# A change to a kernel

A Trainium2 kernel in raw Bass. Each change is traced through the code before it is run; then its result is given, and at the end why.

## The inputs

From the reference program:

~~~python
D_MODEL = 1024
BATCH = 1
SEQ = 1024
DEPTH = 2
GRID_W = 64
HEAD_DIM = 64
BLOCK = 128
A_HEADS = 8
A_KV = 2
B_HEADS = 8
B_KV = 2
WINDOW = 128
C_HEADS = 16
NA_ROWS = 8
NA_COLS = 16
MEM_LEN = 256
M_HEADS = 4
M_HEAD_DIM = 128
MEM_W = M_HEADS * M_HEAD_DIM
REL_BUCKETS = 32
REL_MAX_DIST = 128
ROPE_THETA = 10000.0
EPS = 1e-6
MIX_EVEN = A_HEADS * HEAD_DIM + B_HEADS * HEAD_DIM + MEM_W
MIX_ODD = C_HEADS * HEAD_DIM + MEM_W
SPLIT_EVEN = [A_HEADS * HEAD_DIM, A_KV * HEAD_DIM, A_KV * HEAD_DIM,
              B_HEADS * HEAD_DIM, B_KV * HEAD_DIM, B_KV * HEAD_DIM,
              MEM_W, MIX_EVEN]
SPLIT_ODD = [C_HEADS * HEAD_DIM, C_HEADS * HEAD_DIM, C_HEADS * HEAD_DIM,
             MEM_W, MIX_ODD]
IN_EVEN = sum(SPLIT_EVEN)
IN_ODD = sum(SPLIT_ODD)
N_EVEN = (DEPTH + 1) // 2
N_ODD = DEPTH // 2
DEPTH_2 = 1
N_MIXERS = 4
POOL_WINDOWS = (2, 4, 8, 16)
POOL_GROUP = D_MODEL // len(POOL_WINDOWS)
S5_GROUP = 16
S5_GROUPS = D_MODEL // S5_GROUP
S5_STATE = 64
def setup_inputs(seed=0):
    out = dict(first_inputs(seed))
    for name, value in second_inputs(seed + 1).items():
        if name != "x":
            out[name + "_2"] = value
    return out
def setup_inputs(seed=0):
    import zlib
    import numpy as np
    out = dict(_drawn_inputs(seed))
    spreads = {}
    factors = {'norm_gain': 5.195,
     'mem_norm_gain': 8.0,
     'q_norm_a': 8.0,
     'k_norm_a': 8.0,
     'sink_b': 8.0,
     'rel_bias': 3.097,
     'norm_mix_g_2': 4.008,
     'norm_ffn_g_2': 4.763,
     'pool_b_2': 6.988,
     'ffn_conv_b_2': 8.0}
    for name, (base, spread) in spreads.items():
        noise = np.random.default_rng([zlib.crc32(name.encode()), seed]).standard_normal(out[name].shape)
        drawn = base * np.exp(spread * noise) if base else spread * noise
        out[name] = __import__('jax').numpy.asarray(drawn.astype(out[name].dtype))
    for name, factor in factors.items():
        out[name] = (out[name] * factor).astype(out[name].dtype)
    return out
~~~

## The kernel

This version passes the check below. Parts that the changes do not touch are left out, as marked.

~~~python
import math
from contextlib import ExitStack
import numpy as np
import concourse.bass as bass
from concourse import mybir
F = mybir.dt.float32
R = mybir.dt.float32r
ALU = mybir.AluOpType
ACT = mybir.ActivationFunctionType
AX = mybir.AxisListType
S = 1024
DM = 1024
MEM = 256
# ... lines 14 to 16 left out
HT_TILES = HID // 128
C_G0, C_G1, C_MEMG, C_FING, C_MIXG, C_FFNG, C_POOLB, C_POOLS = (8 * i for i in range(8))
C_CB = 64
C_CW = C_CB + 2 * HT_TILES
NCOL = C_CW + 3 * 2 * HT_TILES
NRAW, NSPL = 3, 6
MEM_UNITS, MEM_RAW = 32, 7
B_S, B_PT, B_O, B_X = 2, 4, 6, 7
# ... lines 25 to 35 left out
        self.sem, self.n = sem, 0
    def add(self, k=1):
        self.n += k
        return self.n
# ... lines 40 to 42 left out
    def wait_ge(self, signal, value):
        if value > self.met.get(id(signal), 0):
            self.met[id(signal)] = value
            self.e.wait_ge(signal.sem, value)
class Half:
    def __init__(self, first, tiles, n, width, bank, last, rhs, kind, to):
        self.first, self.tiles, self.n, self.width, self.bank = first, tiles, n, width, bank
        self.last, self.rhs, self.kind, self.to = last, rhs, kind, to
        self.k0 = [sum(tiles[:j]) for j in range(len(tiles))]
        self.no = self.ea = self.ed = self.va = self.vd = self.vt = self.vp = 0
class Norm:
    def __init__(self, src, n, stat, base, bank, second=None):
        self.src, self.n, self.stat, self.base, self.bank, self.second = src, n, stat, base, bank, second
# ... lines 56 to 58 left out
        self.nd, self.nh, self.lo = [0] * 8, [0] * 8, [0] * 8
        self.col = self.ring = self.dst = None
        self.before = []
class Chunk:
    def __init__(self, no, layer, i, kind, j, q_slot, kv_slot, keys, wants, slots, wide, bias, sink):
        self.no, self.layer, self.i, self.kind, self.j = no, layer, i, kind, j
        self.q_slot, self.kv_slot, self.keys, self.wants = q_slot, kv_slot, keys, wants
        self.n_slots, self.cols = slots
        self.wide, self.bias, self.sink = wide, bias, sink
        self.mem, self.grid = kind == "m", kind == "c"
        self.sg = 1 if self.grid and i % 2 == 0 else 0
        self.nh = 1 if self.mem else 2
        self.gate = [0, 0]
# ... lines 72 to 75 left out
        self.c, self.pp, self.h, self.x, self.t, self.no = c, pp, h, x, 2 * pp + x, no
# ... lines 77 to 80 left out
        self.slot = 0
# ... lines 82 to 85 left out
        both = [k for k in self.span[0] if k in self.span[1]]
# ... lines 87 to 100 left out
        self.c, self.pp, self.no, self.fin, self.yc, self.pv, self.rec = c, pp, no, fin, yc, pv, rec
# ... lines 102 to 105 left out
        self.hi, self.xb, self.lo = pa + 1, pa + 2, pp + 1
# ... lines 107 to 117 left out
        self.kind, self.at, self.group, self.unit, self.x = kind, at, group, unit, x
# ... lines 119 to 123 left out
        self.quad, self.i, self.no = quad, i, no
        self.first = i in (0, 1, 3)
        u, x = quad.unit % 2, quad.x
        self.bank = (Y_BANKS[u][x], X_BANKS[x], Y_BANKS[u][x], Z_BANKS[x], Y_BANKS[u][x], Z_BANKS[x], Y_BANKS[u][x])[i]
# ... lines 128 to 132 left out
def build(nc, d):
    ctx = ExitStack()
    with ctx:
        def sb(name, shape, dt=F):
            return ctx.enter_context(nc.sbuf_tensor(name, shape, dt))
        def signal(name):
            return Signal(ctx.enter_context(nc.semaphore(name)))
# ... lines 140 to 151 left out
        EO = sb("EO", [128, 3200])
        ID = sb("ID", [128, 128])
        ON = sb("ON", [128, 1])
        MH = sb("MH", [128, 1])
        COL = sb("COL", [128, NCOL])
# ... lines 157 to 159 left out
        SK = sb("SK", [128, 8])
        PCT = sb("PCT", [128, 4, 16])
        SS = sb("SS", [128, 16])
        SM = sb("SM", [128, 16])
# ... lines 164 to 167 left out
        PS = ctx.enter_context(nc.psum_tensor("PS", [128, 8, 512], F))
# ... lines 169 to 171 left out
        COS = EO[:, 0:512].rearrange("p (t f) -> p t f", t=8)
        SIN = EO[:, 512:1024].rearrange("p (t f) -> p t f", t=8)
        RA, RBUF = EO[:, 1024:1536], EO[:, 1536:2048]
        MX = EO[:, 0:2048].rearrange("p (c n) -> p c n", c=8)
        BT = [EO[:, 768 * i:768 * i + 768] for i in range(4)]
        SGB = [SG[:, :], X[:, 3, :]]
# ... lines 178 to 184 stand in the diff
        HSET = [EO[:, 2 * PW * i:2 * PW * i + PW] for i in range(2)]
        DSET = [EO[:, 2 * PW * i + PW:2 * PW * i + PW + 512] for i in range(2)]
        HBUF = [PY[:, 1024:1536], PY[:, 1536:2048], SG[:, 0:512], SG[:, 512:1024]]
# ... lines 188 to 216 left out
        def q_at(slot, part, a=0, b=S):
            o = slot * 2048 + part * 1024
            return QKV[:, o + a:o + b]
        def k_at(slot, x, part, a=0, b=S):
            o = 4096 + slot * 6144 + 2048 * x + 1024 * part
            return QKV[:, o + a:o + b]
# ... lines 223 to 233 left out
        def mem_at(part, c):
            return QKV[:, 2048 * part + 256 * c:2048 * part + 256 * c + 256]
        def p_at(c, slot, a, b):
            if c.cols * (slot + 1) > 3072:
                return EO[:, 2048 + a:2048 + b]
            return PY[:, c.cols * slot + a:c.cols * slot + b]
# ... lines 240 to 245 stand in the diff
        d_y = [signal(f"d_y{i}") for i in range(2)]
        d_ys = [signal(f"d_ys{i}") for i in range(7)]
        d_bt = [signal(f"d_bt{i}") for i in range(4)]
        d_keep = signal("d_keep")
        d_bias, d_tab, d_out, d_mkv = (signal(n) for n in ("d_bias", "d_tab", "d_out", "d_mkv"))
        s_init = signal("s_init")
        s_whi, s_wlop, s_wlov, s_wused = (signal(n) for n in ("s_whi", "s_wlop", "s_wlov", "s_wused"))
        s_mm, s_ea, s_ed, s_flip, s_rs, s_rp = (signal(n) for n in ("s_mm", "s_ea", "s_ed", "s_flip", "s_rs", "s_rp"))
# ... lines 254 to 256 left out
        s_sq, s_acc, s_sums, s_var, s_pow, s_bcast = (signal(n) for n in ("s_sq", "s_acc", "s_sums", "s_var", "s_pow", "s_bcast"))
        s_nd, s_nh, s_nlp, s_nlv = (signal(n) for n in ("s_nd", "s_nh", "s_nlp", "s_nlv"))
# ... lines 259 to 272 left out
        def put(*step):
            steps.append(step)
# ... lines 275 to 289 left out
        def load_next():
            v = at["load"]
            put("load", v)
            raw_at.append(d_raw[raw_slot(v)].add(16 * len(units[v](raw_slot(v)))))
            at["load"] += 1
# ... lines 295 to 311 left out
        def ahead(i):
            while at["split"] < min(i + NSPL - 1 + (4 if at["deep"] else 0), len(subs)):
                no = at["split"]
                split_place(no)
                u = subs[no][0]
                while at["load"] <= min(u + (MEM_RAW if at["load"] < MEM_UNITS else NRAW) - 1, len(units) - 1):
                    load_next()
                s_whi.add()
                if no < at["both"]:
                    on = s_wlov if no % (2 if no < 2 * MEM_UNITS else 3) else s_wlop
                else:
                    on = s_wlov if at["second"] and no >= at["second"] and no % 4 == 3 else s_wlop
                half_lo.append((on, on.add()))
                put("split", no)
                at["split"] += 1
# ... lines 327 to 348 left out
        def products(h):
            for j in range(len(h.tiles)):
                if h.last:
                    ahead(h.first + j)
                elif j == 0:
                    ahead(h.first)
                if j == len(h.tiles) - 1:
                    h.no = s_mm.add()
                if h.last:
                    used[h.first + j] = (s_mm, h.no) if j == len(h.tiles) - 1 else (s_wused, s_wused.add())
# ... lines 359 to 365 stand in the diff
        f1, rope_end = {"after": (s_flip, 0)}, [0, 0]
        gate_busy, held_by = {}, {}
        sg_free, yo_free = {}, []
        slot_free = {"Q0": (s_score, 0), "Q1": (s_score, 0), "Q3": (s_score, 0), "KV0": (s_pv, 0), "KV1": (s_pv, 0)}
        def leave(h):
            if h.kind == "gate":
                flush_late()
                gate_busy[h.to[0].sg, h.n] = True
# ... lines 374 to 379 stand in the diff
                at["f1"] = h.to[0] if h.kind == "v" else True
            h.ea, h.ed = s_ea.n, s_ed.n
            s_ea.add(a)
            s_ed.add(v)
            if h.kind in ("v", "rope"):
                h.f1 = f1["after"]
            if h.kind == "vg":
                h.f1 = fg_after[h.n]
            h.slot_free = slot_free.get(h.to[1]) if len(h.to) > 1 else None
            if h.kind == "x":
                h.x_back = xt[h.to[0]]
            if h.kind == "gate":
                h.sg = sg_free.get((h.to[0].sg, h.n))
            put("leave", h)
            if h.kind in ("hl", "q", "qg", "mv"):
                ready[h.to[0]] = [(s_ed, s_ed.n)]
            if h.kind == "gate":
                h.to[0].gate[h.n] = s_ed.n
# ... lines 398 to 403 stand in the diff
                grid_v[h.to[0], h.n] = h
                return None
            if h.kind in ("v", "vg"):
                return flip_v(h)
            if h.kind == "rope":
                return rope(h)
            return None
# ... lines 411 to 436 left out
        def rope(h):
# ... lines 438 to 492 left out
        def pump(steps=True):
            if at["gen"] is None:
                if at["task"] >= len(tasks):
                    if deferred:
                        step_deferred()
                        return True
                    return False
                at["gen"], at["piece"] = tasks[at["task"]][1](), 0
            at["piece"] += 1
            if next(at["gen"], "end") == "end":
                done[tasks[at["task"]][0]] = True
                at["task"] += 1
                at["gen"], at["piece"] = None, 0
            if steps:
                step_deferred()
            return True
# ... lines 509 to 511 left out
        def run_dense():
            while pump():
                pass
        def run_upto(n, wants=()):
            at["one"] = False
            while at["task"] < n:
# ... lines 518 to 523 stand in the diff
            nh = width // w
            def half(n):
                h = Half(first, tiles, n, w, at["bank"] % 2, n == nh - 1 or only is not None, rhs, kind, to)
                if rhs[0] == "y":
# ... lines 528 to 533 stand in the diff
            def gen():
                for n in range(nh):
                    yield from half(n)
                    if n < nh - 1:
# ... lines 538 to 547 left out
        def flush_acc():
            while held:
                put("acc", *held.pop(0))
        def square(nm, c, need):
            flush_acc()
            for j in range(1 if nm.second is None else 2):
                if c == 0:
                    put("square", nm, c, j, need, None, (s_turn, s_turn.n), (s_sums, s_sums.n))
                    nm.acc[j] = (s_sq, s_sq.add())
                    continue
                i = at["ys"] % 3
                at["ys"] += 1
                put("square", nm, c, j, need, i, ys_after[i], nm.acc[j])
                held.append((nm, j, i, s_sq.add(), nm.acc[j]))
                nm.acc[j] = ys_after[i] = (s_acc, s_acc.add())
# ... lines 563 to 579 left out
        def norm_split(nm, col, dst, ring, before, need):
            nm.col, nm.dst, nm.ring, nm.before = col, dst, ring, before
            for c in range(9):
                if c < 8:
                    nm.nd[c] = s_nd.add()
                    put("nscale", nm, c, need[c])
                if c:
                    nm.nh[c - 1] = s_nh.add()
                    put("nsplit", nm, c - 1)
                if c > 1:
                    low_part(nm, c - 2)
                if c:
                    yield
            low_part(nm, 7)
# ... lines 594 to 598 left out
        def ht_half(n):
            return lambda part, c: HT[:, part, c, 512 * n:512 * n + 512]
# ... lines 601 to 758 left out
        def gate_held():
            name, _, pieces = tasks[at["task"]]
# ... lines 761 to 785 left out
        def chunk_loop(layer, q_task, beside, rows, w_in, gate0, w_out, chunk_of, steps_of, env):
# ... lines 787 to 829 left out
            end = len(tasks)
# ... lines 831 to 924 left out
        def even_layer(env):
# ... lines 926 to 962 left out
            def chunk_of(i):
# ... lines 964 to 969 left out
                def keys(t):
                    lo, hi = max(t - 1, 0), min(t + 2, 8)
# ... lines 972 to 1036 left out
        mem_norm = Norm(lambda c: MX[:, c, :], MEM, SM, 0, B_O)
        for layer in (0, 1):
            w = d["w_mem"][layer]
            for h in range(4):
                c0 = [(128 * h, 128)]
                proj(f"mk{layer}{h}", [w_cols(w, 0, 4, c0), w_cols(w, 4, 4, c0)], "hl", (f"mk{layer}", None, layer, 1.0, h), ("mem", 0), MEM)
            for g in range(2):
                c0 = [(512 + 256 * g, 256)]
                proj(f"mv{layer}{g}", [w_cols(w, k, 2, c0) for k in (0, 2, 4, 6)], "mv", (f"mv{layer}", None, layer, g), ("memT", 0), 512)
        assert len(units) == MEM_UNITS
# ... lines 1047 to 1064 stand in the diff
        ffn = [Norm(half_of(n), 512, (SN, SM)[n], 512 * n, B_S + n) for n in (0, 1)]
        h_norms = [x_norm, l1]
        def first_norm():
            yield
            yield
            for c in range(8):
                square(x_norm[0], c, xt[c])
                yield
            def first_half():
                yield
# ... lines 1075 to 1081 stand in the diff
                yield
                square(x_norm[1], c, xt[c])
                yield
            flush_acc()
            for _ in split:
# ... lines 1087 to 1176 left out
        def turn_sums():
            for k in range(4):
# ... lines 1179 to 1183 left out
                def parts(src, b, need, k=k):
                    yield
                    yield
                    hi = (s_ta, s_ta.add())
# ... lines 1188 to 1350 left out
        for no, p in enumerate(run):
# ... lines 1352 to 1567 left out
        def split_hidden(g, b, i, no):
            r, landed = u_landed[g, b, i]
            hi = (s_uh, s_uh.add())
# ... lines 1571 to 1578 left out
        def odd_tail():
# ... lines 1580 to 1596 left out
            while pump():
# ... lines 1598 to 1600 left out
                elif at["task"] >= len(tasks) - 4:
                    for _ in other:
                        pass
                    start_products()
        mem_tasks = len(tasks)
        env0.update(last=even_last, tail=even_tail)
# ... lines 1607 to 1613 stand in the diff
        mem_end = (ready["mk1"][0], ready["mv1"][0], s_mm.n)
        slot_free["Q0"] = slot_free["Q1"] = slot_free["Q3"] = (s_mm, s_mm.n)
        slot_free["KV1"] = (d_mkv, 32)
        d_mkv.add(32)
        put("mem keep", mem_end)
        put("tables")
        for _ in even:
# ... lines 1621 to 1626 left out
        for _ in odd:
# ... lines 1628 to 1631 left out
        for i, (u, _, _) in enumerate(subs):
# ... lines 1633 to 1644 left out
        def tensor_program(e):
            w = Waits(e)
            until = {b: (s_mm, 0) for b in range(8)}
# ... lines 1648 to 1653 left out
                w.wait_ge(*half_lo[i])
                return ws(i, 0, 256), ws(i, 1, 256)
            def flip(src, bank):
# ... lines 1657 to 1663 stand in the diff
                    wh, wl = weights(h.first + j)
                    end = j == len(h.tiles) - 1
                    if j == 0:
                        w.wait_ge(*until[h.bank])
                    a = 512 * h.n
                    for k in range(h.tiles[j]):
                        c = h.rhs[1] * (h.rhs[0] == "y") + h.k0[j] + k
                        if h.rhs[0] == "memT":
                            w.wait_ge(*mem_norm.lo[c])
# ... lines 1673 to 1677 left out
                        if h.rhs[0] == "mem":
                            w.wait_ge(*mem_norm.lo[c])
# ... lines 1680 to 1688 left out
                    if end:
                        m.then_inc(s_mm.sem, 1)
# ... lines 1691 to 1693 left out
                elif kind == "flip v":
                    h, i, _, _, vd, _ = of
                    src = F1 if h.kind == "v" else FG[h.n]
                    w.wait_ge(s_ea, h.ea + OPS[h.kind][0])
# ... lines 1698 to 1714 left out
                elif kind == "score":
# ... lines 1716 to 1720 left out
                    for i, b in enumerate(s.banks):
                        w.wait_ge(*until[b])
                        out = PS[:, b, 0:s.cut]
                        if c.mem:
                            m0 = 256 * c.j
# ... lines 1726 to 1787 left out
                elif kind == "finish":
                    f, = of
                    w.wait_ge(s_rec, f.rec)
                    w.wait_ge(*until[B_X])
# ... lines 1792 to 1797 left out
                elif kind == "sums":
# ... lines 1799 to 1803 left out
                    w.wait_ge(*until[B_X])
# ... lines 1805 to 1808 left out
                    m.then_inc(s_sums.sem, 1)
                    until[B_X] = (s_var, nm.var2 + 1 if both else nm.var)
                elif kind == "bcast":
                    nm, = of
                    both = nm.second is not None
                    if both:
# ... lines 1815 to 1825 stand in the diff
                elif kind == "pool mm":
                    n, g, o, u, bank, px = of
                    (h0, l0), (h1, l1_) = weights(u), weights(u + 1)
                    for k in (0, 1):
                        w.wait_ge(s_pp, blocks[n, 2 * g + k].lo)
                    w.wait_ge(*until[bank])
                    cols, sl = slice(128 * o, 128 * o + 128), slice(512 * n, 512 * n + 512)
                    three(PS[:, bank, :], h0[:, cols], l0[:, cols], HT[:, 0, 2 * g, sl], HT[:, 1, 2 * g, sl], True, False)
                    three(PS[:, bank, :], h1[:, cols], l1_[:, cols], HT[:, 0, 2 * g + 1, sl], HT[:, 1, 2 * g + 1, sl], False, True).then_inc(s_pm.sem, 1)
                    until[bank] = (s_px, px)
                elif kind == "ffn mm":
                    p, n, j = of
                    wh, wl = weights(p.first + j)
                    end = j == len(p.tiles) - 1
                    if j == 0:
                        w.wait_ge(*until[p.bank])
# ... lines 1842 to 1852 left out
                elif kind == "product":
# ... lines 1854 to 1857 left out
                    w.wait_ge(*until[p.bank])
# ... lines 1859 to 1868 left out
        def scalar_program(e):
            w = Waits(e)
            def act(out, in_, func=ACT.Copy, **more):
                return e.activation(out, in_, func, **more)
            def key_high(h, x):
                hi = k_at(h.to[2], x, 0, 512 * h.n, 512 * h.n + 512)
                scale = s8 if h.kind == "kg" else 1.0
                for y in (x, 1 - x):
                    act(hi[HALF[y], :], PS[HALF[x], h.bank, :], scale=scale).then_inc(s_ea.sem, 1)
            w.wait_ge(s_init, 1)
            act(YB[:, 0:1], ON[:, :], ACT.Square)
            for kind, *of in steps:
# ... lines 1881 to 1887 stand in the diff
                    elif ws_at[i] >= NSPL:
                        w.wait_ge(s_pv, at["deep"][1])
                    act(ws(i, 0, n), RAW[raw_slot(u)][:, o:o + n]).then_inc(s_whi.sem, 1)
                elif kind == "leave":
# ... lines 1892 to 1894 left out
                    ps = PS[:, h.bank, 0:h.width]
                    a, b = 512 * h.n, 512 * h.n + 512
                    w.wait_ge(s_mm, h.no)
                    if h.kind == "vg":
# ... lines 1899 to 1901 left out
                        act(to[:, 0:4:3], ps.rearrange("p (r w c) -> p w r c", w=2, c=32)).then_inc(s_ea.sem, 1)
# ... lines 1903 to 1905 left out
                    if h.kind in ("v", "rope"):
                        w.wait_ge(*h.f1)
                        act(F1[:, 0:h.width], ps).then_inc(s_ea.sem, 1)
                        continue
                    if h.kind == "gate":
# ... lines 1911 to 1914 left out
                        act(SGB[h.to[0].sg][:, a:b], ps, ACT.Tanh, scale=0.5).then_inc(s_ea.sem, 1)
                        continue
                    if h.slot_free is not None:
                        w.wait_ge(*h.slot_free)
# ... lines 1919 to 1928 stand in the diff
                        for x in (0, 1):
                            act(q_at(slot, x, a, b)[HALF[x], :], ps[HALF[x], :], scale=s8).then_inc(s_ea.sem, 1)
                    elif h.kind == "qg":
                        for x in (0, 1):
                            act(by_tiles(q_at(slot, x, a, b))[HALF[x]], of_rows(ps)[HALF[x]], scale=1.0).then_inc(s_ea.sem, 1)
# ... lines 1934 to 1937 left out
                elif kind == "flip v":
                    h, i, vt, _, _, free = of
# ... lines 1940 to 1942 left out
                    src, hi, _ = v_parts(h, i)
                    act(hi, src, scale=1.0).then_inc(s_ea.sem, 1)
# ... lines 1945 to 1949 left out
                elif kind == "rope 4":
# ... lines 1951 to 1954 left out
                    if h.to[3] == "q":
                        for x in (0, 1):
                            act(q_at(slot, x, a, b)[HALF[x], :], PS[HALF[x], h.turned, :], scale=s8).then_inc(s_ea.sem, 1)
                    else:
                        for y in (0, 1):
                            act(k_at(slot, 0, 0, a, b)[HALF[y], :], PS[HALF[0], h.turned, :], scale=1.0).then_inc(s_ea.sem, 1)
# ... lines 1961 to 1964 left out
                elif kind == "exp":
# ... lines 1966 to 1969 left out
                    if s.c.bias is None:
                        w.wait_ge(s_turn, s.turned)
                        if s.fresh:
                            w.wait_ge(s_sums, s.fresh)
# ... lines 1974 to 1977 left out
                    if s.c.sink is not None:
                        k = s.c.sink[s.h]
                        act(st[:, 3:4], SK[:, k:k + 1], ACT.Exp, bias=st[:, 1:2]).then_inc(s_sink.sem, 1)
                elif kind == "turn":
# ... lines 1982 to 1986 left out
                    act(PT[:, pb, 0, 0:n], PS[:, B_PT + pb, 0:n], scale=1.0).then_inc(s_pth.sem, 1)
                elif kind == "finish":
                    f, = of
                    if not f.c.mem:
                        w.wait_ge(s_pv, f.pv)
                        w.wait_ge(s_fin, f.fin)
                        for x in (0, 1):
                            act(YB[HALF[x], :], PS[HALF[1 - x], B_O, 256 * x:256 * x + 256]).then_inc(s_yc.sem, 1)
                elif kind == "square":
                    nm, c, j, need, i, after, prev = of
                    scale = 1.0 if j == 0 else COL[:, nm.second + c:nm.second + c + 1]
                    w.wait_ge(*need)
                    if after is not None:
                        w.wait_ge(*after)
                    if c == 0:
                        w.wait_ge(*prev)
                        a = 1024 * j + nm.base
# ... lines 2004 to 2009 stand in the diff
                    act(nm.dst(0, c), nm.ring[c % len(nm.ring)][:, 0:nm.n]).then_inc(s_nh.sem, 1)
                elif kind == "y back":
# ... lines 2012 to 2031 left out
                elif kind == "half leave":
                    p, n = of
                    ps, T = PS[:, p.bank, :], HBUF[p.buf]
# ... lines 2035 to 2038 left out
                    if n == 0:
                        act(TAIL[:, p.at, :], ps[:, 510:512]).then_inc(s_fa.sem, 1)
                    act(T, ps, ACT.Identity, bias=COL[:, C_CB + col:C_CB + col + 1],
                        scale=COL[:, C_CW + 4 * HT_TILES + col:C_CW + 4 * HT_TILES + col + 1]).then_inc(s_fa.sem, 1)
# ... lines 2043 to 2073 left out
                elif kind == "centre":
# ... lines 2075 to 2077 left out
                    act(t, X[:, c, :], ACT.Identity, bias=COL[:, C_CB + col:C_CB + col + 1],
                        scale=COL[:, C_CW + 4 * HT_TILES + col:C_CW + 4 * HT_TILES + col + 1]).then_inc(s_ga.sem, 1)
# ... lines 2080 to 2083 left out
                elif kind == "u split":
                    src, landed, b, k, no, _, _ = of
                    w.wait_ge(*landed)
                    w.wait_ge(s_gm, no)
                    act(moving(b, 0, k), src).then_inc(s_uh.sem, 1)
# ... lines 2089 to 2095 stand in the diff
                for x in (0, 1):
                    dst = q_at(slot, x, a, b)
                    w.wait_ge(s_ea, ea + x + 1)
                    take(dst[HALF[1 - x], :], ps[HALF[x], :], dst[HALF[x], :], s8).then_inc(s_ed.sem, 1)
            def put_grid_q(ps, slot, a, b, ea):
                for x in (0, 1):
                    dst = by_tiles(q_at(slot, x, a, b))
                    w.wait_ge(s_ea, ea + x + 1)
                    take(dst[HALF[1 - x]], of_rows(ps)[HALF[x]], dst[HALF[x]]).then_inc(s_ed.sem, 1)
            def key_low(h, ps, x, ea):
                hi, lo = (k_at(h.to[2], x, part, 512 * h.n, 512 * h.n + 512) for part in (0, 1))
                w.wait_ge(s_ea, ea)
                for y in (x, 1 - x):
                    take(lo[HALF[y], :], ps[HALF[x], :], hi[HALF[x], :], s8 if h.kind == "kg" else 1.0).then_inc(s_ed.sem, 1)
            e.memset(ON[:, :], 1.0).then_inc(s_init.sem, 1)
            e.memset(MH[:, :], -0.5).then_inc(s_init.sem, 1)
            for kind, *of in steps:
# ... lines 2113 to 2120 left out
                elif kind == "leave":
                    h, = of
                    ps = PS[:, h.bank, 0:h.width]
# ... lines 2124 to 2127 left out
                    if h.kind == "x":
                        xs = X[:, h.to[0], a:b]
                        w.wait_ge(s_mm, h.no)
                        w.wait_ge(*h.x_back)
                        e.tensor_tensor(xs, xs, ps, ALU.add).then_inc(s_ed.sem, 1)
                    elif h.kind == "gate":
                        sl = SGB[h.to[0].sg][:, a:b]
                        w.wait_ge(s_ea, h.ea + 1)
# ... lines 2136 to 2147 stand in the diff
                    elif h.kind == "q":
                        put_q(ps, slot, a, b, h.ea)
                    elif h.kind == "qg":
                        put_grid_q(ps, slot, a, b, h.ea)
# ... lines 2152 to 2156 left out
                elif kind == "flip v":
                    h, i, _, va, _, _ = of
                    src, hi, lo = v_parts(h, i)
                    w.wait_ge(s_ea, va)
                    take(lo, src, hi).then_inc(s_ed.sem, 1)
                elif kind == "rope 1":
# ... lines 2163 to 2166 left out
                    e.tensor_scalar(SS[:, 0:8], SS[:, 0:8], 1.0 / 64, EPS, ALU.mult, ALU.add).then_inc(s_ed.sem, 1)
                elif kind == "rope 3":
# ... lines 2169 to 2172 left out
                    e.tensor_tensor(a3, a3, SS[:, 8:16].unsqueeze(2).to_broadcast([128, 8, 64]), ALU.mult).then_inc(s_ed.sem, 1)
# ... lines 2174 to 2233 left out
                elif kind == "finish":
# ... lines 2235 to 2249 left out
                    if c.mem:
                        w.wait_ge(s_pv, f.pv)
                        w.wait_ge(s_fin, f.fin + 1)
                        e.tensor_tensor(y, PS[:, B_O, 0:256], sg, ALU.mult).then_inc(s_fin.sem, 1)
                        continue
                    w.wait_ge(s_yc, f.yc + 2)
                    for x in (0, 1):
                        e.tensor_tensor(YB[HALF[x], :], YB[HALF[x], :], PS[HALF[x], B_O, 256 * x:256 * x + 256], ALU.add).then_inc(s_fin.sem, 1)
                    w.wait_ge(s_fin, f.fin + 3)
                    e.tensor_tensor(y, yb, sg, ALU.mult).then_inc(s_fin.sem, 1)
# ... lines 2260 to 2266 left out
                elif kind == "sums":
                    nm, = of
                    st, nt = nm.stat, nm.n // 128
                    w.wait_ge(s_sums, nm.sums)
                    w.wait_ge(s_bcast, nm.before_stat)
                    e.tensor_scalar(st[:, 0:nt], PS[:, B_X, 0:nt], 1.0 / DM, EPS, ALU.mult, ALU.add).then_inc(s_var.sem, 1)
                elif kind == "second sums":
                    nm, = of
                    st = nm.stat
                    w.wait_ge(s_pow, nm.rstd)
                    e.scalar_tensor_tensor(out=st[:, 8:12], in0=PS[:, B_X, 4:8], scalar=1.0 / DM, in1=st[:, 4:8],
                                           op0=ALU.mult, op1=ALU.mult).then_inc(s_var.sem, 1)
                    w.wait_ge(s_var, nm.var2 + 1)
                    e.tensor_tensor(st[:, 8:12], st[:, 8:12], st[:, 4:8], ALU.mult).then_inc(s_var.sem, 1)
                    w.wait_ge(s_var, nm.var2 + 2)
                    e.tensor_scalar(st[:, 8:12], st[:, 8:12], EPS, None, ALU.add).then_inc(s_var.sem, 1)
                elif kind == "second root":
# ... lines 2284 to 2294 stand in the diff
                            w.wait_ge(sig, value)
                    if c >= len(nm.ring):
                        w.wait_ge(*nm.lo[c - 4])
                    e.scalar_tensor_tensor(out=T, in0=nm.src(c), scalar=COL[:, nm.col + c:nm.col + c + 1], in1=PS[:, nm.bank, 0:nm.n],
                                           op0=ALU.mult, op1=ALU.mult).then_inc(s_nd.sem, 1)
                elif kind == "nsplit lo":
                    nm, c = of
                    w.wait_ge(s_nh, nm.nh[c])
                    e.tensor_tensor(nm.dst(1, c), nm.ring[c % len(nm.ring)][:, 0:nm.n], f32(nm.dst(0, c)), ALU.subtract).then_inc(s_nlv.sem, 1)
                elif kind == "y back":
                    n, c, i, _, yh, lo, _ = of
# ... lines 2306 to 2309 left out
                elif kind == "last y":
                    n, yh, _, _, _, _ = of
# ... lines 2312 to 2314 left out
                elif kind == "pool columns":
                    w.wait_ge(s_exp, of[0])
                    e.tensor_tensor(PSB[:, :], COL[:, C_POOLB:C_POOLB + 8], COL[:, C_POOLS:C_POOLS + 8], ALU.mult).then_inc(s_pd.sem, 1)
                    e.tensor_tensor(GFM, COL[:, C_FING:C_FING + 8], COL[:, C_MIXG:C_MIXG + 8], ALU.mult).then_inc(s_pd.sem, 1)
                elif kind == "block sum":
# ... lines 2320 to 2322 left out
                    w.wait_ge(s_bcast, fin[n].bcast)
# ... lines 2324 to 2370 left out
                elif kind == "half conv":
                    p, n = of
                    ps, T = PS[:, p.bank, :], HBUF[p.buf]
# ... lines 2374 to 2389 left out
                elif kind == "turn lo":
                    src, b, k, hi = of
# ... lines 2392 to 2432 left out
                elif kind == "u split":
                    src, _, b, k, _, hi, lo = of
                    w.wait_ge(*hi)
                    e.tensor_tensor(moving(b, 1, k), src, f32(moving(b, 0, k)), ALU.subtract).then_inc(s_ulv.sem, 1)
                elif kind == "pool mm":
                    n, g, o, _, bank, _ = of
# ... lines 2439 to 2443 left out
        def gpsimd_program(e):
            w = Waits(e)
            def root(st, a, b, n):
                return e.tensor_tensor(st[:, b:b + n], st[:, a:a + n], MH[:, 0:1].to_broadcast([128, n]), ALU.pow)
            w.wait_ge(s_init, 2)
            for kind, *of in steps:
# ... lines 2450 to 2461 left out
                elif kind == "second sums":
                    nm, = of
                    w.wait_ge(s_var, nm.var2 + 3)
                    root(nm.stat, 8, 12, 4).then_inc(s_pow.sem, 1)
                elif kind == "rope 1":
                    h, = of
                    w.wait_ge(s_ed, h.vd + 2)
                    root(SS, 0, 8, 8).then_inc(s_rs.sem, 1)
                elif kind == "rope 2":
# ... lines 2471 to 2476 left out
                    e.tensor_tensor(a3, x3, GQ[:, gi:gi + 1, :].to_broadcast([128, 8, 64]), ALU.mult).then_inc(s_rp.sem, 1)
# ... lines 2478 to 2482 left out
                    for hh in range(2):
                        for s in range(2):
                            e.tensor_tensor(b5[:, :, hh, :, s, :], a5[:, :, hh, :, 1 - s, :], t5[:, :, :, s, :], ALU.mult).then_inc(s_rp.sem, 1)
                    w.wait_ge(s_rp, h.vp2 + 5)
                    e.tensor_tensor(a4, a4, COS[:, 4 * h.n:4 * h.n + 4, :].unsqueeze(2).to_broadcast([128, 4, 2, 64]), ALU.mult).then_inc(s_rp.sem, 1)
                    w.wait_ge(s_rp, h.vp2 + 6)
                    e.tensor_tensor(RA, RA, RBUF, ALU.add).then_inc(s_rp.sem, 1)
                elif kind == "y back":
                    n, c, i, landed, yh, lo, _ = of
                    if lo[0] is s_ylp:
                        sl = slice(512 * n, 512 * n + 512)
                        w.wait_ge(s_yh, yh)
                        w.wait_ge(d_ys[i], landed)
                        e.tensor_tensor(y_at(c, 1)[:, sl], YF[i], f32(y_at(c, 0)[:, sl]), ALU.subtract).then_inc(s_ylp.sem, 1)
# ... lines 2497 to 2510 stand in the diff
                    u, = of
                    slot = raw_slot(u)
# ... lines 2513 to 2526 left out
                elif kind == "tables":
# ... lines 2528 to 2530 left out
                    e.dma_start(GQ[:, 0, :], bass.AP(d["qn"].tensor, 0, [[0, 128], [1, 64]])).then_inc(d_tab.sem, 16)
                    e.dma_start(GQ[:, 1, :], bass.AP(d["kn"].tensor, 0, [[0, 128], [1, 64]])).then_inc(d_tab.sem, 16)
# ... lines 2533 to 2639 left out
def shape_constants():
# ... lines 2641 to 2647 left out
    pct = np.stack([w / np.minimum(np.arange(16) + 1, w) for w in (2, 4, 8, 16)]).astype(f)
    pct = np.ascontiguousarray(np.broadcast_to(pct, (128, 4, 16)))
# ... lines 2650 to 2660 left out
def kernel(**inputs):
# ... lines 2662 to 2665 left out
    cols = np.concatenate([by_col(v) for v in (
# ... lines 2667 to 2669 left out
    arrays = dict(
        xT=a["x"][0].T, memT=a["mem"][0].T, cols=cols, qn=a["q_norm_a"][0], kn=a["k_norm_a"][0],
        sink=a["sink_b"][0], band=band_tables(a["rel_bias"]), grid=grid_tables(a["rpb_c"][0]),
# ... lines 2673 to 2690 left out
~~~

## The check

Each version is built for the chip and then run in the instruction-level simulator with its race detector on. The run must end, and the outputs must be finite and agree with the reference within bounds. A version can fail by a data race, a semaphore race, a deadlock, NaN or inf, wrong values, a read of memory that it has not written, or a refusal by the build. The simulator fills memory that was never written with NaN and refuses most reads of bytes that still belong to an earlier tile.

## Change 1, to the kernel above

~~~diff
--- before.py
+++ after.py
@@ -178,7 +178,8 @@
         FG = [X[:, 1, :], X[:, 2, :]]
         YG = PY[:, 2560:3584]
         HRING = [EO[:, 512 * i:512 * i + 512] for i in range(4)]
-        MRING = [EO[:, 2048 + 256 * i:2304 + 256 * i] for i in range(4)]
+        MROOT = EO[:, 2048:2304]
+        MK = [EO[:, 2304 + 256 * i:2560 + 256 * i] for i in range(2)]
         GFM = ST[:, :, :].rearrange("p a b -> p (a b)")[:, 0:8]
         HIST = YB[:, 0:128].rearrange("p (c n) -> p c n", c=8)
         PW = 528
@@ -240,6 +241,7 @@
         def bias_at(j):
             o = (1024, 2048)[j % 2]
             return EO[:, o:o + 768].rearrange("p (h n) -> p h n", h=2)
+        s_mroot, d_col = signal("s_mroot"), signal("d_col")
         d_const, d_mem = signal("d_const"), [signal(f"d_mem{i}") for i in range(2)]
         d_x = [signal(f"d_x{c}") for c in range(8)]
         d_raw = [signal(f"d_raw{i}") for i in range(MEM_RAW)]
@@ -359,7 +361,7 @@
                 put("mm", h, j)
                 if j < len(h.tiles) - 1:
                     yield
-        OPS = {"hl": (1, 1), "q": (2, 2), "k": (4, 4), "kg": (4, 4), "qg": (2, 2), "v": (1, 0), "vg": (3, 0), "rope": (1, 0), "gate": (1, 1), "mv": (1, 1), "x": (0, 1)}
+        OPS = {"hl": (1, 1), "q": (2, 2), "k": (4, 4), "kg": (4, 4), "qg": (2, 2), "v": (1, 0), "vg": (3, 0), "rope": (1, 0), "gate": (1, 1), "mv": (2, 2), "x": (0, 1)}
         tasks, done, deferred, late = [], {}, [], []
         ready, xt = {}, [(d_x[c], 16) for c in range(8)]
         fg_after, grid_v = [(d_keep, 48)] * 2, {}
@@ -374,6 +376,8 @@
             a, v = OPS[h.kind]
             if h.kind in ("k", "kg"):
                 a, v = a // 2, v // 2
+            if h.rhs[0] == "mem":
+                v = 2
             if h.kind in ("v", "rope"):
                 while at["f1"]:
                     step_deferred(name=at["f1"])
@@ -398,6 +402,8 @@
             if h.kind == "x":
                 xt[h.to[0]] = (s_ed, s_ed.n)
             h.end = (s_ea if h.kind in ("v", "vg", "rope") else s_ed, (s_ea if h.kind in ("v", "vg", "rope") else s_ed).n)
+            if h.rhs[0] == "mem":
+                h.end = (s_ed, h.ed + 1)
             if h.kind in ("k", "kg"):
                 return other_head(h)
             if h.kind == "vg" and h.to[0] != "vc0":
@@ -518,6 +524,7 @@
                 pump()
             while any(g[2] in wants for g in deferred):
                 step_deferred()
+        rootless = []
         def proj(name, us, kind, to, rhs, width=S, apart=False, only=None):
             first, tiles = add_units(us)
             w = min(width, 512)
@@ -528,6 +535,9 @@
                     h.y = {c: yp[c][n] for c in range(rhs[1], rhs[1] + sum(tiles))}
                 at["bank"] += 1
                 yield from products(h)
+                if rootless is not None:
+                    rootless.append(h)
+                    return
                 g = leave(h)
                 if g is not None:
                     defer(g, h.to[0])
@@ -1047,18 +1057,38 @@
         at["both"] = len(subs)
         for i in range(2):
             d_mem[i].add(16)
-        for c in range(8):
-            square(mem_norm, c, (d_mem[c // 4], 16))
-        for _ in range(6):
+        load_next()
+        put("constants")
+        for _ in range(5):
             load_next()
         put("x load")
+        def mem_split(c):
+            mem_norm.nh[c] = s_nh.add()
+            mem_norm.lo[c] = (s_nlv, s_nlv.add())
+            put("mem split", c)
+        for c in range(4):
+            mem_split(c)
+        ahead(3 - NSPL)
+        for c in range(4, 8):
+            mem_split(c)
+        for c in range(0, 8, 2):
+            pump()
+            square(mem_norm, c, (d_mem[c // 4], 16))
+            square(mem_norm, c + 1, (d_mem[c // 4], 16))
+        flush_acc()
+        pump()
         closing = close(mem_norm)
         next(closing)
-        ahead(0)
+        next(closing)
+        pump()
         for _ in closing:
             pass
-        for _ in norm_split(mem_norm, C_MEMG, mem_at, MRING, [], [(d_mem[1], 16)] * 8):
-            pass
+        put("mem root")
+        halves_done, rootless = rootless, None
+        for h in halves_done:
+            leave(h)
+        pump()
+        pump()
         x_norm = [Norm(half_of(n), 512, SS, 512 * n, B_S + n) for n in (0, 1)]
         l1 = [Norm(half_of(n), 512, SS, 512 * n, B_S + n) for n in (0, 1)]
         fin = [Norm(half_of(n), 512, SS, 512 * n, B_S + n, C_FING) for n in (0, 1)]
@@ -1075,7 +1105,7 @@
                 yield
                 yield from close(x_norm[0])
                 yield
-                yield from norm_split(x_norm[0], C_G0, ht_half(0), HRING, [(s_nd, 8)], xt)
+                yield from norm_split(x_norm[0], C_G0, ht_half(0), HRING, [(s_nlv, 8), (s_sums, 1)], xt)
             split = first_half()
             for c in range(8):
                 next(split)
@@ -1607,7 +1637,7 @@
         env1.update(before=l1_second(), last=odd_last, tail=odd_tail)
         next(even)
         for i, _ in enumerate(first_norm()):
-            for _ in range(1 + i % 2):
+            for _ in range(1 + i % 2 * (i > 15)):
                 if at["task"] < mem_tasks:
                     pump()
         run_upto(mem_tasks, ("mv0", "mv1"))
@@ -1657,7 +1687,6 @@
                 for i in range(4):
                     m = e.transpose(PS[:, bank, 128 * i:128 * i + 128], src[:, 128 * i:128 * i + 128], ID[:, :])
                 return m
-            w.wait_ge(d_const, 64)
             for kind, *of in steps:
                 if kind == "mm":
                     h, j = of
@@ -1815,11 +1844,15 @@
                         w.wait_ge(s_var, nm.var3)
                     else:
                         w.wait_ge(s_pow, nm.rstd)
+                    w.wait_ge(d_const, 48)
                     for b, o in [(nm.bank, 4)] + ([(nm.bank + 2, 12)] if both else []):
                         w.wait_ge(*until[b])
                         for t in range(nm.n // 128):
                             m = e.transpose(PS[:, b, 128 * t:128 * t + 128], nm.stat[:, o + t:o + t + 1].to_broadcast([128, 128]), ID[:, :])
                     m.then_inc(s_bcast.sem, 1)
+                    if nm is mem_norm:
+                        until[nm.bank] = (s_mroot, 1)
+                        continue
                     until[nm.bank] = (s_nd, nm.nd[7]) if not both else (s_pd, blocks[nm.bank - B_S, 7].scaled)
                     if both:
                         until[nm.bank + 2] = until[nm.bank]
@@ -1881,7 +1914,8 @@
                 if kind == "split":
                     i, = of
                     u, o, n = subs[i]
-                    w.wait_ge(d_const, 64)
+                    w.wait_ge(d_col, 16)
+                    w.wait_ge(d_const, 48)
                     w.wait_ge(d_raw[raw_slot(u)], raw_at[u])
                     if ws_before[i] is not None:
                         w.wait_ge(*used[ws_before[i]])
@@ -1919,10 +1953,13 @@
                     slot = h.to[2]
                     if h.kind == "mv":
                         src, hi, _ = mem_v_parts(h)
-                        act(hi, src).then_inc(s_ea.sem, 1)
+                        w.wait_ge(s_pow, mem_norm.rstd)
+                        for t in (0, 1):
+                            act(hi[:, :, t], src[:, :, t], scale=SM[:, 4 + t:5 + t]).then_inc(s_ea.sem, 1)
                     elif h.kind == "hl" and h.rhs[0] == "mem":
                         m0 = 256 * h.to[4]
-                        act(k_at(slot, 0, 0, m0, m0 + 256), ps, scale=1.0).then_inc(s_ea.sem, 1)
+                        w.wait_ge(s_ed, h.ed + 1)
+                        act(k_at(slot, 0, 0, m0, m0 + 256), MK[h.to[4] % 2], scale=1.0).then_inc(s_ea.sem, 1)
                     elif h.kind == "hl":
                         act(q_at(slot, 0, a, b), ps, scale=h.to[3]).then_inc(s_ea.sem, 1)
                     elif h.kind == "q":
@@ -2004,6 +2041,14 @@
                         act(PY[:, a:a + nm.n], nm.src(c), ACT.Square, scale=scale).then_inc(s_sq.sem, 1)
                     else:
                         act(YS[:, i, 0:nm.n], nm.src(c), ACT.Square, scale=scale).then_inc(s_sq.sem, 1)
+                elif kind == "mem split":
+                    c, = of
+                    w.wait_ge(d_mem[c // 4], 16)
+                    w.wait_ge(d_col, 16)
+                    act(mem_at(0, c), MX[:, c, :], scale=COL[:, C_MEMG + c:C_MEMG + c + 1]).then_inc(s_nh.sem, 1)
+                elif kind == "mem root":
+                    w.wait_ge(s_bcast, mem_norm.bcast)
+                    act(MROOT, PS[:, B_O, 0:MEM]).then_inc(s_mroot.sem, 1)
                 elif kind == "nsplit":
                     nm, c = of
                     w.wait_ge(s_nd, nm.nd[c])
@@ -2089,7 +2134,7 @@
         def vector_program(e):
             w = Waits(e)
             def take(out, src, hi, scale=1.0):
-                if scale == 1.0:
+                if isinstance(scale, float) and scale == 1.0:
                     return e.tensor_tensor(out, src, f32(hi), ALU.subtract)
                 return e.scalar_tensor_tensor(out=out, in0=src, scalar=scale, in1=f32(hi), op0=ALU.mult, op1=ALU.subtract)
             def put_q(ps, slot, a, b, ea):
@@ -2136,12 +2181,16 @@
                         e.scalar_tensor_tensor(out=sl, in0=sl, scalar=1.0, in1=ps, op0=ALU.add, op1=ALU.mult).then_inc(s_ed.sem, 1)
                     elif h.kind == "mv":
                         src, hi, lo = mem_v_parts(h)
+                        for t in (0, 1):
+                            w.wait_ge(s_ea, h.ea + t + 1)
+                            take(lo[:, :, t], src[:, :, t], hi[:, :, t], SM[:, 4 + t:5 + t]).then_inc(s_ed.sem, 1)
+                    elif h.kind == "hl" and h.rhs[0] == "mem":
+                        m0, t = 256 * h.to[4], MK[h.to[4] % 2]
+                        w.wait_ge(s_mm, h.no)
+                        w.wait_ge(s_mroot, 1)
+                        e.tensor_tensor(t, ps, MROOT, ALU.mult).then_inc(s_ed.sem, 1)
                         w.wait_ge(s_ea, h.ea + 1)
-                        take(lo, src, hi).then_inc(s_ed.sem, 1)
-                    elif h.kind == "hl" and h.rhs[0] == "mem":
-                        m0 = 256 * h.to[4]
-                        w.wait_ge(s_ea, h.ea + 1)
-                        take(k_at(slot, 0, 1, m0, m0 + 256), ps, k_at(slot, 0, 0, m0, m0 + 256)).then_inc(s_ed.sem, 1)
+                        take(k_at(slot, 0, 1, m0, m0 + 256), t, k_at(slot, 0, 0, m0, m0 + 256)).then_inc(s_ed.sem, 1)
                     elif h.kind == "hl":
                         w.wait_ge(s_ea, h.ea + 1)
                         take(q_at(slot, 1, a, b), ps, q_at(slot, 0, a, b), h.to[3]).then_inc(s_ed.sem, 1)
@@ -2284,11 +2333,18 @@
                     nm, = of
                     w.wait_ge(s_pow, nm.rstd2)
                     e.tensor_tensor(nm.stat[:, 12:16], nm.stat[:, 12:16], nm.stat[:, 4:8], ALU.mult).then_inc(s_var.sem, 1)
+                elif kind == "mem split":
+                    c, = of
+                    w.wait_ge(d_mem[c // 4], 16)
+                    w.wait_ge(d_col, 16)
+                    w.wait_ge(s_nh, mem_norm.nh[c])
+                    take(mem_at(1, c), MX[:, c, :], mem_at(0, c), COL[:, C_MEMG + c:C_MEMG + c + 1]).then_inc(s_nlv.sem, 1)
                 elif kind == "nscale":
                     nm, c, need = of
                     T = nm.ring[c % len(nm.ring)][:, 0:nm.n]
                     w.wait_ge(s_bcast, nm.bcast)
-                    w.wait_ge(d_const, 64)
+                    w.wait_ge(d_col, 16)
+                    w.wait_ge(d_const, 48)
                     w.wait_ge(*need)
                     if c == 0:
                         for sig, value in nm.before:
@@ -2497,14 +2553,17 @@
         def sync_program(e):
             w = Waits(e)
             slot_unit = {}
-            for i in range(2):
+            def mem_load(i):
                 e.dma_start(MX[:, 4 * i:4 * i + 4, :], d["memT"][512 * i:512 * i + 512, :].rearrange("(c p) n -> p c n", p=128)).then_inc(d_mem[i].sem, 16)
-            e.dma_start(COL[:, :], d["cols"]).then_inc(d_const.sem, 16)
-            e.dma_start(ID[:, :], d["ident"]).then_inc(d_const.sem, 16)
-            e.dma_start(PCT[:, :, :], d["pct"]).then_inc(d_const.sem, 16)
-            e.dma_start(SK[:, :], bass.AP(d["sink"].tensor, 0, [[0, 128], [1, 8]])).then_inc(d_const.sem, 16)
+            mem_load(0)
+            e.dma_start(COL[:, :], d["cols"]).then_inc(d_col.sem, 16)
             for kind, *of in steps:
-                if kind == "x load":
+                if kind == "constants":
+                    mem_load(1)
+                    e.dma_start(ID[:, :], d["ident"]).then_inc(d_const.sem, 16)
+                    e.dma_start(PCT[:, :, :], d["pct"]).then_inc(d_const.sem, 16)
+                    e.dma_start(SK[:, :], bass.AP(d["sink"].tensor, 0, [[0, 128], [1, 8]])).then_inc(d_const.sem, 16)
+                elif kind == "x load":
                     for c in range(8):
                         e.dma_start(X[:, c, :], d["xT"][128 * c:128 * c + 128, :]).then_inc(d_x[c].sem, 16)
                 elif kind == "load":
~~~

### Trace

1. The hunks in order.
 - EO views: MRING goes; MROOT = EO[2048:2304], MK = EO[2304:2560] and EO[2560:2816].
 - New semaphores s_mroot and d_col.
 - OPS "mv" becomes (2,2); a "mem" half counts v = 2 and ends at `h.ed + 1`.
 - `rootless` holds back leaves.
 - The memory schedule: loads, "constants", "mem split", pumps, close, "mem root", held leaves.
 - The first x norm waits on s_nlv 8 and s_sums 1; fewer pumps during it.
 - Tensor: the global d_const wait goes, bcast waits 48, bank 6 is freed by s_mroot.
 - Scalar and vector: d_col 16 and d_const 48; new "mv" and memory "hl" leaves, mem split, mem root.
 - `take` accepts an AP scale.
 - Sync: COL signals d_col; ID, PCT and SK signal d_const.

2. Constants. d_const now receives ID, PCT and SK, 3 × 16 = 48, and every printed wait is 48. COL gives d_col 16. Can the reordering starve a reader? Sync issues mem_load(0), COL, load 0, then "constants", and unit 0 is the first use of its raw slot. The tensor engine's first ID use is bcast, behind `w.wait_ge(d_const, 48)`. Scalar waits for both in "split". ON for "sums" is reached through the squares, and scalar waited s_init first. This closes for the printed readers.

3. Loads and pumps. Six explicit loads are made; `ahead(3 - NSPL)` is ahead(-3), whose limit is -3+5 = 2, so subs 0 and 1 are split, and load 6 is added by `load <= 6`. That gives seven loads for MEM_RAW = 7. The expression `no < 2 * MEM_UNITS` indicates two subs per memory unit, so a two-unit "mk" has four products. Pumps 1 to 4 emit mk00 and append it to `rootless`; pumps 5 and 6 emit the first two products of mk01.

4. Could a third half in bank 0 wait for a root that the tensor queue reaches later? Only mk00 (one projection bank) and half of mk01 (the other) precede closing. Bcast and "mem root" follow, then leave(mk00), and pumps 7 and 8 finish mk01 with its own leave. mk02 comes after bcast. No circular wait follows at four products per task.

5. Memory split. Scalar writes `mem_at(0, c)` with a COL scale and increments s_nh 1..8. Vector waits on `mem_norm.nh[c]`, writes the low part and increments s_nlv 1..8. The matmul waits on `mem_norm.lo[c]`, which the plan sets to those values. The AP scale avoids the equality test through `isinstance(scale, float) and scale == 1.0`. The per-partition scale is a legal ScalarE and VectorE operand by the Trainium skill's ScalarE and VectorE pages. Middle trip c = 4: wait on d_mem[1], nh = 5, lo = 5. Last trip: both reach 8. Closed.

6. MX against HRING, both in EO[0:2048]. HRING's first write now waits for s_nlv 8 and s_sums 1. The first covers the vector reads of MX and, through s_nh, scalar's split reads; the second covers the square chain. s_nd is no longer used by mem_norm, and its `until` branch leaves through `continue`. Closed.

7. Memory keys. For mk00 vector waits on s_mm and s_mroot 1, writes MK[0], and s_ed reaches 1; scalar waits for that, writes the high part, and s_ea increments; vector waits, writes the low part, and s_ed reaches 2. mk01 uses MK[1] and values 3 and 4. Does mk02 overwrite MK[0] too early? Before its own low part, mk01 waited for scalar, and scalar had waited for s_ed 3, hence for the mk00 low part at 2. MK[0] is free. The bank ends at `h.ed + 1`, after vector's only PSUM read. The last key half follows the same alternation. MROOT is [128,256], as wide as `ps`.

8. Lifetime of EO[2048:2816]. bias_at, BT and p_at also name these columns. `mem_end` takes `ready["mk1"]`, the full s_ed count of the last key half, and "mem keep" and "tables" follow it in the plan. The waits of the bias and band loads are left out, so nothing is concluded against them.

9. Memory values. The matmul works on gained but unnormalised memory, and SM[:, 4+t] supplies the token root for tile t, with token rows on partitions. Scalar waits on `s_pow, mem_norm.rstd`; vector inherits it through s_ea. OPS (2,2) matches two scalar and two vector increments. The layout inside mem_v_parts is left out, but `[:, :, t]` with two token tiles is coherent with a width of 512.

10. The same hunk in time. The scalar lines are `for t in (0, 1): act(hi[:, :, t], src[:, :, t], scale=...)`; the vector lines are `w.wait_ge(s_ea, h.ea + t + 1)` then `take(lo[:, :, t], src[:, :, t], ...)`. A width of 512 fp32 is one whole 2 KiB bank, so t = 0 and t = 1 lie in the same bank over the same 128 partitions. With h.ea = e, scalar finishes t = 0 and s_ea is e+1. Vector may then read t = 0 from PSUM while scalar reads t = 1. Is there a wait that orders these two? Vector waits only for e+1 before its first take; scalar's second activation waits for nothing of vector. None orders them.

11. Does disjointness save them? The PSUM page of the Trainium skill states that ScalarE and VectorE must not be in one bank and 32-partition quadrant at once, reads against reads included, even at disjoint columns; the colliding reads mostly return wrong data. Removed with the old block was `w.wait_ge(s_ea, h.ea + 1)` after a single activation, which had ended scalar's PSUM access before vector began. By contrast put_q staggers over HALF[x], hence distinct quadrants, and "finish" waits for `f.yc + 2` before vector touches the bank. The new stagger has neither protection. With back-to-back activations the overlap is ordinary, from mv00 onward.

12. The other new PSUM accesses. Memory keys have a single reader, vector. "mem root" reads bank 6 after bcast, and the next writer waits on (s_mroot, 1). Both close.

13. Weighing. The schedule, counts, aliases and operands that are printed close. The remaining fault is the unordered scalar t = 1 and vector t = 0 reads of one PSUM bank in the "mv" leave, first met at mv00. Whether the detector applies the rule to two reads at disjoint columns is the uncertainty. The forecast is a bank conflict reported as a data race, with a pass as the main alternative.

Verdict before the run: it fails with a data race (chance of passing: 45 in 100).

### Result

The version failed with a data race.

~~~text
PsumBankConflict: PSUM bank conflict (core 0): DVE READ(PS) and the earlier Activation READ(PS) both use PSUM bank 0, partitions 0-31, and nothing orders them: the earlier instruction is Activation instruction #63 and engine DVE is only synchronized with Activation instructions through #62.
Prior Instruction I-2945 : ACT Activation out=[dt.float32r@QKV_set+8448:[[16384, 128], [512, 2], [1, 128]]] in=[dt.float32@PS_set+256:[[4096, 128], [1, 256]], 0, dt.float32@SM_set+5:[[16, 128], [1, 1]], 0] func=ActivationFunctionType.Copy  update:S[s_ea]++1
Current Instruction I-8874 : DVE TensorScalarPtr wait:S[s_ea]>=5 out=[dt.float32r@QKV_set+8320:[[16384, 128], [512, 2], [1, 128]]] in=[dt.float32@PS_set:[[4096, 128], [1, 256]], dt.float32@SM_set+4:[[16, 128], [1, 1]], dt.float32@QKV_set+8192:[[16384, 128], [512, 2], [1, 128]]] op0=AluOpType.mult reverse0=False op1=AluOpType.subtract reverse1=False apply_transpose=False is_tensor_scalar_addr=False is_scalar_tensor_tensor=True is_tensor_tensor_scan=False negate_second_output=False  update:S[s_ed]++1
~~~

## Trying a fix

Steps 10 and 11 found this fault. The prior `Activation` is the t = 1 read at `PS_set+256`; the DVE read at `PS_set` is t = 0, waiting only for `s_ea` >= 5, synchronised through #62 while #63 still reads bank 0. Both scalar reads must end before vector's first.

~~~diff
--- before.py
+++ after.py
@@ -2183,5 +2183,5 @@
                         src, hi, lo = mem_v_parts(h)
                         for t in (0, 1):
-                            w.wait_ge(s_ea, h.ea + t + 1)
+                            w.wait_ge(s_ea, h.ea + 2)
                             take(lo[:, :, t], src[:, :, t], hi[:, :, t], SM[:, 4 + t:5 + t]).then_inc(s_ed.sem, 1)
                     elif h.kind == "hl" and h.rhs[0] == "mem":
~~~

The wait for `h.ea + 2` puts both scalar reads of the bank before either vector read. Scalar's second activation waits for nothing of vector, so no circular wait arises, and no count changes. The printed key and root readers need no like change. What remains is a fault hidden behind the first, most likely in the left-out waits of the loads that reuse EO[2048:2816], the columns of MROOT and MK. A pass is more likely. Chance of passing: 77 in 100.

The patched version passed the check.

The run confirms that `h.ea + 2` ends this conflict and that no second fault shows in the simulator; the patched version was not run on a chip. It cures the fault and gives up only the overlap of ScalarE's t = 1 read with VectorE's t = 0 read. "Both scalar reads must end before vector's first" is too strong: ScalarE's t = 1 activation could instead wait for VectorE's t = 0 `take`.

## Why change 1 failed

The rule is on the Trainium skill's PSUM page: two engines may not access one PSUM bank and 32-partition quadrant at once, even for two reads of different columns.

In the passing kernel one activation covered both halves, and `w.wait_ge(s_ea, h.ea + 1)` ended ScalarE's access before VectorE began.

The page reports PSUM_COLLISION, status 1004 and mostly wrong data for ScalarE-read with VectorE-read when they overlap, so on a chip this pair could return wrong values; the version was not run there.

The trace in hindsight. The forecast of change 1 was right. Step 10 decided it, by asking what orders VectorE's t = 0 read against ScalarE's t = 1 read; step 11 added that disjoint columns do not help. Step 4's "precede closing" is loose: pump 6 emits its product of mk01 after two steps of `closing`.

The result settles step 13's doubt: the detector does flag two reads at disjoint columns. It also agrees with step 9's guess of a coherent layout, with PSUM offsets 0 and 256 for the two halves.

Step 3's four products per mk, and so step 4, leaned on left-out unit lines. Step 11's quadrants for `HALF[x]` rested on left-out lines too, and step 8 left the bias and band waits open. The patched version passed, so the check found no fault at any of them.

To carry over. When two engines use one PSUM bank and 32-partition quadrant, check that each access by one is ordered, either way round, against each access by the other, reads against reads included. When an evacuation is split into pieces that two engines read, a wait for a piece's own producer is not enough if the next piece lies in the same bank and quadrant and nothing orders the other engine's access to it; separate columns give no protection.
